# A change to a kernel

A Trainium2 kernel in Tile. Each change is traced through the code before it is run; then its result is given, and at the end why.

## The inputs

From the reference program:

~~~python
D_MODEL = 1024
BATCH = 1
SEQ = 512
DEPTH = 2
N_A = DEPTH // 2
N_B = DEPTH - N_A
HEAD_DIM = 64
MEM_LEN = 256
N_MEM_HEADS = 4
MEM_WIDTH = N_MEM_HEADS * HEAD_DIM
MIX_WIDTH = D_MODEL - MEM_WIDTH
CONV_CH = MIX_WIDTH
CONV_WIDTH = 31
N_FOX_HEADS = MIX_WIDTH // HEAD_DIM
D_FF = 2816
FFN_CONV_WIDTH = 3
BLOCK_Q = 128
RMS_EPS = 1e-6
LN_EPS = 1e-5
GRID_W = 64
CHUNK = 128
Q_BLOCK = 128
D_A = D_MODEL // 2
H_A = 8
HD_A = D_A // H_A
D_B = D_MODEL // 2
H_B = D_B // HEAD_DIM
KV_HEADS = 2
Q_PER_KV = H_B // KV_HEADS
D_KV = KV_HEADS * HEAD_DIM
ROPE_AXIS_DIM = HEAD_DIM // 2
ROPE_THETA = 10000.0
EPS = 1e-6
SPLITS = (D_A, D_A, D_A, D_B, D_KV, D_KV, D_B)
D_IN = sum(SPLITS)
D_MIX = D_A + D_B
_drawn_inputs = setup_inputs
def setup_inputs(seed=0):
    out = dict(first_inputs(seed))
    for name, value in second_inputs(seed + 1).items():
        if name != "x":
            out[name + "_2"] = value
    return out
def setup_inputs(seed=0):
    import zlib
    import numpy as np
    out = dict(_drawn_inputs(seed))
    spreads = {}
    factors = {'ln_b': 2.724, 'g_mem': 6.029, 'ln_a_b_2': 3.948, 'q_norm_g_2': 8.0, 'k_norm_g_2': 8.0}
    for name, (base, spread) in spreads.items():
        noise = np.random.default_rng([zlib.crc32(name.encode()), seed]).standard_normal(out[name].shape)
        drawn = base * np.exp(spread * noise) if base else spread * noise
        out[name] = __import__('jax').numpy.asarray(drawn.astype(out[name].dtype))
    for name, factor in factors.items():
        out[name] = (out[name] * factor).astype(out[name].dtype)
    return out
~~~

## The kernel

This version passes the check below. Parts that the changes do not touch are left out, as marked.

~~~python
from collections import deque
from contextlib import ExitStack
import concourse.bass as bass
import concourse.tile as tile
from concourse import mybir
from concourse._compat import with_exitstack
F32 = mybir.dt.float32
F32R = mybir.dt.float32r
I32 = mybir.dt.int32
AF = mybir.ActivationFunctionType
ALU = mybir.AluOpType
AX = mybir.AxisListType
ENG = mybir.EngineType
S = 512
D = 1024
KD = 8
MEM = 256
DFF = 2816
NP = DFF // 128
CH = 768
TAPS = 31
STEPS = 6
TAP0 = 4 * STEPS
NT = TAPS - TAP0
VW = S + 32
VAW = 256 + 12
RMS_EPS = 1e-6
LN_EPS = 1e-5
GROUPS = [list(range(0, 6)), list(range(6, 12)), list(range(12, 17)), list(range(17, 22))]
def ffn_steps():
    steps, todo = [], []
    for g, pairs in enumerate(GROUPS):
        for n, i in enumerate(pairs):
            steps.append(("pair", i))
            if n >= 1:
                steps += todo[:3]
                todo = todo[3:]
        steps += todo
        todo = [("down", g, m) for m in range(8)]
    return steps + todo
def weight_plan():
    plan = []
    def add(*names, cols=1024):
        plan.extend((n, cols) for n in names)
    for i in range(3):
        add(f"ga.{i}", f"gg.{i}")
# ... lines 47 to 51 left out
    for l in range(2):
# ... lines 53 to 61 left out
        for st in ffn_steps():
            if st[0] == "pair":
                add(f"ug{l}.{st[1]}", f"uv{l}.{st[1]}")
            else:
                add(f"dn{l}.{st[1]}.{st[2]}", cols=128 * len(GROUPS[st[1]]))
    for l in range(2):
        add(f"bk{l}")
        add(*[f"bq{l}.{t}" for t in range(4)])
        add(*[f"bw{l}.{c}" for c in range(4)])
        add(f"bv{l}", f"bh{l}.0", f"bh{l}.1", f"bh{l}.2", f"ws{l}", f"bh{l}.3")
        add(*[f"bu{l}.{t}" for t in range(4)])
        add(*[f"bg{l}.{t}" for t in range(4)])
        add(*[f"bo{l}.{m}" for m in range(8)])
    offs, at = {}, 0
    for name, cols in plan:
        offs[name] = (at, cols)
        at += 128 * cols
    return plan, offs, at
PLAN, OFFS, WTOTAL = weight_plan()
ORDER = [n for n, _ in PLAN]
PCOLS = [
    ("g_mix", 16), ("b_glu", 12), ("w_dw_a", 6 * NT), ("b_dw_a", 6), ("ln_g", 6), ("ln_b", 6),
    ("g_kv", 8), ("b_f", 1), ("fq", 3), ("fk", 3), ("g_mem", 8), ("g_ffn", 16), ("w_dw_f", 2 * 44 * 3), ("b_dw_f", 88),
    ("g_final", 8), ("pre_g", 16), ("post_g", 16), ("qn", 2), ("kn", 2), ("onehot", 12), ("sel", 2),
    ("lng2", 8), ("lnb2", 8),
]
POFF, _at = {}, 0
for _n, _w in PCOLS:
    POFF[_n] = (_at, _w)
    _at += _w
PTOTAL = _at
OPB = 34
YB = 16
FOXS = (3,)
WRAW = 3
WLO = 3
WHI = 4
THB = 4
GF = 2
WARM = 16
VB = 3
SUBS = 4
@with_exitstack
def two_blocks_kernel(ctx: ExitStack, tc: tile.TileContext, xT, memT, wflat, params, ident_d, mask_d,
                      rope, sbrow, pgrow, out):
    nc = tc.nc
    V, A, G, T = nc.vector, nc.scalar, nc.gpsimd, nc.tensor
    gp = ctx.enter_context(tc.tile_pool(name="gp", bufs=1))
    pp = ctx.enter_context(tc.tile_pool(name="pp", bufs=1, space=bass.MemoryType.PSUM))
    def op(dt=F32R, n="op"):
        return gp.tile([128, 512], dt, tag="op", name=n, bufs=OPB)
    def ps(tag, bufs):
        return pp.tile([128, 512], F32, tag=tag, name=tag, bufs=bufs)
    def ps_mm():
        return ps("mm", 4)
    def ps_s():
        return ps("s", 2)
    def ps_t():
        return ps("t", 2)
    def small(shape, n, bufs=4):
        return gp.tile(shape, F32, tag=n, name=n, bufs=bufs)
    prm = gp.tile([128, PTOTAL], F32, name="prm")
    gmix = gp.tile([128, 16], F32, name="gmix")
    ident = gp.tile([128, 128], F32, name="ident")
    identr = gp.tile([128, 128], F32R, name="identr")
    maskr = gp.tile([128, 128], F32R, name="maskr")
    mraw = op(F32, "mraw")[:, :128]
    ones = gp.tile([128, 128], F32, name="ones")
    onesr = gp.tile([128, 128], F32R, name="onesr")
    gfp = gp.tile([128, 8], F32, name="gfp")
    qg8 = gp.tile([128, 2], F32, name="qg8")
    x = [gp.tile([128, S], F32, name=f"x{k}") for k in range(KD)]
    def P(name, i=0, w=1):
        if name == "g_mix":
            return gmix[:, i:i + w]
        o = POFF[name][0] + i
        return prm[:, o:o + w]
    def tt(o, a, b, f):
        V.tensor_tensor(out=o, in0=a, in1=b, op=f)
    def stt(o, a, s, b, f0, f1):
        V.scalar_tensor_tensor(out=o, in0=a, scalar=s, in1=b, op0=f0, op1=f1)
    def ts(o, a, s1, f0, s2=None, f1=None):
        if f1 is None:
            V.tensor_scalar(out=o, in0=a, scalar1=s1, scalar2=None, op0=f0)
        else:
            V.tensor_scalar(out=o, in0=a, scalar1=s1, scalar2=s2, op0=f0, op1=f1)
    def act(o, a, f, **k):
        A.activation(out=o, in_=a, func=f, **k)
    def f32(ap):
        return ap.bitcast(F32)
    def mm(o, l, r, start, stop):
        T.matmul(out=o, lhsT=l, rhs=r, start=start, stop=stop)
    def mm3(o, lh, ll, rh, rl, start, stop):
        mm(o, lh, rh, start, False)
        mm(o, lh, rl, False, False)
        mm(o, ll, rh, False, stop)
# ... lines 158 to 160 left out
    def later(n, fn):
        delayed.append((clock[0] + n, fn))
    def tick():
        clock[0] += 1
        while delayed and min(d[0] for d in delayed) <= clock[0]:
            i = min(range(len(delayed)), key=lambda j: delayed[j][0])
            delayed.pop(i)[1]()
        if back:
            back.popleft()()
    def flush():
        while delayed:
            i = min(range(len(delayed)), key=lambda j: delayed[j][0])
            delayed.pop(i)[1]()
    def drain():
        while back or delayed:
            tick()
    def run(gen, n=None):
        for _ in gen:
            tick()
            if n is not None:
                n -= 1
                if n == 0:
                    return False
        return True
    def chain(gens):
        for g in gens:
            yield from g
    def split(src, hi, lo, n=0):
        A.copy(hi, src)
        if n:
            later(n, lambda: tt(lo, src, f32(hi), ALU.subtract))
        else:
            tt(lo, src, f32(hi), ALU.subtract)
    def split_scaled(src, s, hi, lo, n=0):
        act(hi, src, AF.Copy, scale=s)
        if n:
            later(n, lambda: stt(lo, src, s, f32(hi), ALU.mult, ALU.subtract))
        else:
            stt(lo, src, s, f32(hi), ALU.mult, ALU.subtract)
    wat = {"dma": 0, "split": 0}
    raws, parts = {}, {}
    def wdma_to(i):
        while wat["dma"] <= min(i, len(ORDER) - 1):
            n = wat["dma"]
            off, c = OFFS[ORDER[n]]
            raws[n] = gp.tile([128, 1024], F32, tag="wraw", name="wraw", bufs=WRAW)
            nc.sync.dma_start(out=raws[n][:, :c], in_=wflat[off:off + 128 * c].rearrange("(p c) -> p c", p=128))
            wat["dma"] += 1
    def wsplit_to(i):
        while wat["split"] <= min(i, len(ORDER) - 1):
            n = wat["split"]
            wdma_to(n)
            if ORDER[n][:2] in ("cd", "ws"):
                return
            c = OFFS[ORDER[n]][1]
            raw = raws.pop(n)
            hi = gp.tile([128, 1024], F32R, tag="whi", name="whi", bufs=WHI)
            lo = gp.tile([128, 1024], F32R, tag="wlo", name="wlo", bufs=WLO)
            split(raw[:, :c], hi[:, :c], lo[:, :c])
            parts[n] = hi, lo
            wat["split"] += 1
            wdma_to(n + 2)
    def raw_weights(name):
        i = ORDER.index(name)
        assert wat["split"] == i
        wdma_to(i + 2)
        wat["split"] += 1
        return raws.pop(i)
    def weights(name):
        i = ORDER.index(name)
        wsplit_to(i)
        return i, parts.pop(i)
    def mt(name, ops, evac, ks=None, ahead=2):
        i, (hi, lo) = weights(name)
        o = ps_mm()
        n = len(ops)
        w = ops[0][0].shape[-1]
        for e, k in enumerate(ks or range(n)):
            c = slice(k * 128, (k + 1) * 128)
            mm3(o[:, :w], hi[:, c], lo[:, c], ops[k][0], ops[k][1], e == 0, e == n - 1)
            if e == 1:
                wsplit_to(i + ahead)
            yield
        evac(o)
    def mts(names, ops, evacs):
        ws = []
        for n in names:
            i, w = weights(n)
            ws.append(w)
        os = [ps_mm() for _ in names]
        for k in range(KD):
            c = slice(k * 128, (k + 1) * 128)
            for (hi, lo), o in zip(ws, os):
                mm3(o, hi[:, c], lo[:, c], ops[k][0], ops[k][1], k == 0, k == KD - 1)
            yield
        wsplit_to(i + 2)
        for e, o in zip(evacs, os):
            e(o)
    def token_major(names, ops, width, per, evac, ahead=2):
        nb = ops[0][0].shape[-1] // 128
        os = [ps_mm() for _ in range(nb)]
# ... lines 262 to 273 left out
        for t in range(nb):
            evac(t, os[t])
    def token_blocks(names, ops, width, per, evac):
        ws = []
        for n in names:
# ... lines 279 to 292 left out
    def colsum(srcs, rhs, w=1):
        nb = srcs[0].shape[-1] // 128
        o = ps_t()
        ov = o[:, :nb * len(srcs) * w].rearrange("p (b s w) -> p b s w", b=nb, w=w)
        for s, src in enumerate(srcs):
            for b in range(nb):
                mm(ov[:, b, s, :], src[:, b * 128:(b + 1) * 128], rhs, True, True)
        return ov
    def rsqrt(o, v):
        n = v.shape[-1]
        i = gp.tile([128, 40], I32, tag="rsi", name="rsi", bufs=1)[:, :n]
        t = gp.tile([128, 40], F32, tag="rst", name="rst", bufs=1)[:, :n]
        ts(i, v.bitcast(I32), 1, ALU.logical_shift_right)
        ts(o.bitcast(I32), i, -1.0, ALU.mult, float(0x5F3759DF), ALU.add)
        for _ in range(3):
            tt(t, o, o, ALU.mult)
            stt(t, t, -0.5, v, ALU.mult, ALU.mult)
            stt(o, t, 1.5, o, ALU.add, ALU.mult)
    def spread_a(r, w=128):
        nb = r.shape[1]
        R = gp.tile([128, 4, 128], F32, tag="spread", name="spread", bufs=1)
        V.tensor_copy(R[:, :nb, :].rearrange("p b (g w) -> p b g w", w=w),
                      r.unsqueeze(3).to_broadcast([128, nb, 128 // w, w]))
        return R, nb
    def spread_b(Rn, dst):
        R, nb = Rn
        o = ps_t()
        for b in range(nb):
            T.transpose(out=o[:, b * 128:(b + 1) * 128], in_=R[:, b, :], identity=ident)
        A.copy(dst, o[:, :nb * 128])
    def rb_tile():
        return gp.tile([128, S], F32, tag="rb", name="rb", bufs=1)
    class Sq:
        def __init__(self, n=S, tag="ss"):
            self.ss = gp.tile([128, n], F32, tag=tag, name=tag, bufs=1)
            self.n = n
            self.first = True
        def add(self, src, n=0, **k):
            if self.first:
                act(self.ss, src, AF.Square, **k)
                self.first = False
                return
            q = gp.tile([128, S], F32, tag="sq", name="sq", bufs=2)[:, :self.n]
            act(q, src, AF.Square, **k)
            if n:
                later(n, lambda: tt(self.ss, self.ss, q, ALU.add))
            else:
                tt(self.ss, self.ss, q, ALU.add)
    class Norm:
        def __init__(self, sq, d=D, eps=RMS_EPS):
            self.sq, self.d, self.eps = sq, d, eps
        def a(self):
            c = colsum([self.sq.ss], ones[:, 0:1])[:, :, 0, 0]
            n = c.shape[-1]
            v = small([128, 4], "var")
            self.r = small([128, 4], "rs4")
            ts(v[:, :n], c, 1.0 / self.d, ALU.mult, self.eps, ALU.add)
            rsqrt(self.r[:, :n], v[:, :n])
            self.R = spread_a(self.r[:, :n].unsqueeze(2))
        def b(self, dst=None):
            self.rb = rb_tile() if dst is None else dst
            spread_b(self.R, self.rb)
    def feed(k, gname, gi, sq=None, h=None, n=0):
        h = h or (op(), op())
        split_scaled(x[k], P(gname, gi + k), h[0], h[1], n)
        if sq is not None:
            sq.add(x[k], n)
        return h
    def residual(hs, sq, gname, gi):
        def done(m, o):
            tt(x[m], x[m], o, ALU.add)
            hs.append(feed(m, gname, gi, sq, None, 1))
        return done
    HALVES = ((slice(0, 64), slice(64, 128)), (slice(64, 128), slice(0, 64)))
    def stack_hi(src, tiles, dup):
        for hh, (r, o) in enumerate(HALVES):
            t = tiles[2 * hh] if dup else tiles[hh]
            A.copy(t[r], src[r])
            if dup:
                A.copy(t[o], src[r])
    def stack_lo(src, tiles, dup):
        for hh, (r, o) in enumerate(HALVES):
            if dup:
                h, l = tiles[2 * hh], tiles[2 * hh + 1]
                tt(l[r], src[r], f32(h[r]), ALU.subtract)
                A.copy(l[o], f32(l[r]))
            else:
                t = tiles[hh]
                tt(t[o], src[r], f32(t[r]), ALU.subtract)
    class Pair:
        def __init__(self, wp, nks, value, mask, sink):
            self.wp, self.nks, self.value, self.mask, self.sink = wp, nks, value, mask, sink
            self.nj = nks[-1] // 128
            self.scale = None
        def begin(self):
            self.sums = small([128, 8], "sums", 3)
            self.p = [[None] * 4 for _ in range(2)]
            self.t, self.turned = [None] * 2, [None] * 2
        def scores(self, hh, i):
            nk = self.nks[i]
            self.s = ps_s()
            q = slice(i * 128, (i + 1) * 128)
            terms = self.terms[hh]
            for a, (st, mv) in enumerate(terms):
                mm(self.s[:, :nk], st[:, q], mv[:, :nk], a == 0, a == len(terms) - 1 and not self.mask)
            if self.mask:
                mm(self.s[:, nk - 128:nk], identr, maskr, False, True)
        def maxima(self, hh, i):
            self.nm = small([128, 1], "nmx")
            V.reduce_max(out=self.nm, in_=self.s[:, :self.nks[i]], axis=AX.X, negate=True)
            if self.scale:
                tt(self.nm, self.nm, self.scale(hh, i), ALU.mult)
        def exps(self, hh, i):
            nk = self.nks[i]
            p = self.wp.tile([128, nk], F32, tag=f"p{i}", name=f"p{i}", bufs=3)
            self.p[hh][i] = p
            c = 4 * hh + i
            act(p, self.s[:, :nk], AF.Exp, bias=self.nm, scale=self.scale(hh, i) if self.scale else 1.0,
                accum_out=self.sums[:, c:c + 1])
        def first(self, j):
            return next(i for i, nk in enumerate(self.nks) if nk > j * 128)
        def turn(self, hh, j):
            i0 = self.first(j)
            self.t[hh] = ps_t()
            for i in range(i0, 4):
                T.transpose(out=self.t[hh][:, (i - i0) * 128:(i - i0 + 1) * 128],
                            in_=self.p[hh][i][:, j * 128:(j + 1) * 128], identity=ident)
        def turn_out(self, hh, j):
            w = (4 - self.first(j)) * 128
            th = self.wp.tile([128, S], F32, tag="th", name="th", bufs=THB)[:, :w]
            if hh == 0:
                A.copy(th, self.t[hh][:, :w])
            else:
                V.tensor_copy(th, self.t[hh][:, :w])
            self.turned[hh] = th
        def product(self, j):
            if j == 0:
                self.o = ps_mm()
            v = self.value(j)
            i0 = self.first(j) * 128
            for hh, (r, _) in enumerate(HALVES):
                mm(self.o[r, i0:], v[:, r], self.turned[hh], j == 0, j == self.nj - 1)
        def sums_a(self):
            ri = small([128, 8], "rinv", 2)
            V.reciprocal(out=ri, in_=self.sums)
            self.R = spread_a(ri.rearrange("p (h b) -> p b h", h=2), 64)
        def sums_b(self):
            self.rb = self.wp.tile([128, S], F32, tag="arb", name="arb", bufs=1)
            spread_b(self.R, self.rb)
        def finish(self):
            on = self.wp.tile([128, S], F32, tag="on", name="on", bufs=1)
            tt(on, self.o, self.rb, ALU.mult)
            self.sink(on)
# ... lines 446 to 480 left out
            def value(j, t=t):
                c = slice(j * 256 + t * 128, j * 256 + (t + 1) * 128)
                return vs[:, c]
            def sink(on, t=t):
                outs[t] = (op(), op())
                split(on, outs[t][0], outs[t][1], 1)
            p = Pair(wp, [256] * 4, value, False, sink)
            def prep(p=p, t=t):
                qd = [qd_tile() for _ in range(4)]
                stack_hi(qs[t], qd, True)
                stack_lo(qs[t], qd, True)
                p.terms = [[(qd[2 * hh + a], ks[t][:, hh * 256:(hh + 1) * 256]) for a in range(2)]
                           for hh in range(2)]
# ... lines 494 to 497 left out
    wp0 = ln0.enter_context(tc.tile_pool(name="l0", bufs=1, reuse_waits="tile"))
    dp = ln0.enter_context(tc.tile_pool(name="dram", bufs=1, space=bass.MemoryType.DRAM))
    part = ExitStack()
    wp = part.enter_context(tc.tile_pool(name="l0a", bufs=1, reuse_waits="tile"))
# ... lines 502 to 518 left out
    sq = Sq()
    norm = Norm(sq)
# ... lines 521 to 523 left out
    mrb = wp0.tile([128, MEM], F32, name="mrb")
    def mem_feed(c):
        hi, lo = op(), op()
        for a in range(2):
            cs = slice(a * MEM, (a + 1) * MEM)
            m_sq.add(mem_raw[c][:, cs])
            split_scaled(mem_raw[c][:, cs], P("g_mem", 2 * c + a), hi[:, cs], lo[:, cs])
            mem_ops.append((hi[:, cs], lo[:, cs]))
# ... lines 532 to 536 left out
    def load(i):
        raws4[i] = wp0.tile([128, 4, VW - 4], F32, tag="vr", name="vr", bufs=3)
        for r in range(4):
            nc.gpsimd.dma_start(out=raws4[i][32 * r:32 * r + 32, :, :],
                                in_=parked[i].rearrange("(g c) n -> c g n", g=4)[:, :, r:r + VW - 4])
# ... lines 542 to 556 left out
    def last_taps(i, v):
        def tap(n):
            if n == 0:
                vc.append(op(F32, "vc"))
            y = vc[i]
            src, w = v[:, TAP0 + n:TAP0 + n + S], P("w_dw_a", i * NT + n)
            if n == 0:
                act(y, src, AF.Identity, scale=w, bias=P("b_dw_a", i))
            else:
                stt(y, src, w, y, ALU.mult, ALU.add)
        taps.extend([lambda n=n: tap(n) for n in range(NT)])
    centre = {}
    vq = Sq()
    def centre_c():
        centre["c"] = colsum([vc[0]], ones[:, 0:1])[:, :, 0, 0]
    def centre_a():
        mu = small([128, 4], "mu")
        ts(mu, centre["c"], 1.0 / 128, ALU.mult)
        centre["R"] = spread_a(mu.unsqueeze(2))
    def centre_b():
        centre["b"] = op(F32, "mub")
        spread_b(centre["R"], centre["b"])
    def centred(i):
        tt(vc[i], vc[i], centre["b"], ALU.subtract)
        if i == 0:
            moments(0)
    def moments(i):
        vq.add(vc[i])
        if i:
            tt(vs, vs if i > 1 else vc[0], vc[i], ALU.add)
    def gated(i, oa, og):
        v = wp0.tile([128, VW], F32, tag="v", name="v", bufs=VB)
        V.memset(v[:, :30], 0.0)
        V.memset(v[:, S + 30:], 0.0)
        g = wp0.tile([128, S], F32, tag="gg", name="gg", bufs=1)
# ... lines 592 to 595 left out
        d = dp.tile([128, VW], F32, tag="vd", name="vd", bufs=6)
# ... lines 597 to 607 left out
        for _ in range(WARM):
# ... lines 609 to 614 left out
        ws = [weights(n)[1] for n in ("ga.0", "gg.0")]
# ... lines 616 to 645 left out
    back.extend([lambda c=c: mem_feed(c) for c in range(4)])
# ... lines 647 to 650 left out
    def gate(i):
        pair = []
        yield from mt(f"ga.{i}", h, pair.append)
        yield from mt(f"gg.{i}", h, pair.append)
        gated(i, *pair)
# ... lines 656 to 660 left out
    def mem_key(l):
        def evac(o):
            kf = wp0.tile([128, MEM], F32, tag="mkf", name="mkf", bufs=2)
            tt(kf, o[:, :MEM], mrb, ALU.mult)
            kt = op()
            memk[l].append(kt)
            t = [kt[:, :MEM], kt[:, MEM:]]
            later(28 * l, lambda: stack_hi(kf, t, False))
            later(28 * l + 1, lambda: stack_lo(kf, t, False))
        return evac
    def mem_value(l, ahead=2):
        def evac(t, o):
            cs = slice(t * 256, (t + 1) * 256)
            act(memv[l][:, cs], o[:, :256], AF.Copy, scale=m_norm.r[:, t:t + 1])
        return token_major([f"mv{l}.{c}" for c in range(2)], mem_ops, 256, 4, evac, ahead)
    def queries(to, alloc, nm):
        def evac(o):
            q = alloc()
            stt(q, o, 0.125, nm.rb, ALU.mult, ALU.mult)
            to.append(q)
        return evac
    qs = []
    to_q = queries(qs, lambda: wp0.tile([128, S], F32, tag="qm", name="qm", bufs=2), norm)
# ... lines 684 to 692 left out
    def fill(n, s):
        if n == 0 and s == 4:
            pairs[1].prep()
        if taps:
            taps.popleft()()
        run(gates, GF)
    attention(pairs, fill)
    for _ in gates:
# ... lines 701 to 704 left out
    with tc.manual_schedule():
# ... lines 706 to 720 left out
        R = spread_a(dm.unsqueeze(2))
# ... lines 722 to 729 left out
        R = spread_a(r.unsqueeze(2))
# ... lines 731 to 737 left out
        hs, sq = [], Sq()
        done = residual(hs, sq, "g_ffn", 0)
        gen = mts(["o0.0", "o0.1"], mixed, [lambda o, m=m: done(m, o) for m in range(2)])
        def normed(i):
            if i >= SUBS:
                tt(vc[i], vc[i], dmb, ALU.subtract)
            stt(vc[i], vc[i], P("ln_g", i), lnb, ALU.mult, ALU.mult)
            act(vc[i], vc[i], AF.Silu, bias=P("ln_b", i))
            hl = op(), op()
            A.copy(hl[0], vc[i])
            mixed.append(hl)
        def normed_lo(i):
            hl = mixed[2 + i]
            tt(hl[1], vc[i], f32(hl[0]), ALU.subtract)
# ... lines 752 to 768 left out
    def ffn(l, h, sq, done):
        with tc.tile_pool(name=f"ffn{l}", bufs=1, reuse_waits="tile") as wp:
# ... lines 771 to 773 left out
            def half(i, hf, o):
                wn = ("ug", "uv")[hf]
                w = POFF["w_dw_f"][0] + (l * 44 + hf * NP + i) * 3
                u = wp.tile([128, S], F32, tag=wn, name=wn, bufs=2)
                y = wp.tile([128, S], F32, tag="y" + wn, name="y" + wn, bufs=2)
# ... lines 779 to 781 left out
                def taps():
                    stt(y[:, 1:], u[:, :S - 1], prm[:, w + 1:w + 2], y[:, 1:], ALU.mult, ALU.add)
                    stt(y[:, 2:], u[:, :S - 2], prm[:, w:w + 1], y[:, 2:], ALU.mult, ALU.add)
                    if hf == 0:
                        act(y, y, AF.Silu, bias=P("b_dw_f", l * 44 + i))
                        return
                    stt(y, y, P("b_dw_f", l * 44 + NP + i), ys[i, 0], ALU.add, ALU.mult)
                    ops[i] = [wp.tile([128, S], F32R, tag="yop", name="yop", bufs=YB) for _ in range(2)]
                    split(y, ops[i][0], ops[i][1], 1)
# ... lines 791 to 816 left out
    h, sq1 = [], Sq()
    ffn(0, hs, sq, residual(h, sq1, "g_mix", 8))
    with tc.tile_pool(name="l1", bufs=1, reuse_waits="tile") as wp:
        norm = Norm(sq1)
        qs, hold = [], []
        to_q = queries(qs, lambda: wp.tile([128, S], F32, tag="qm", name="qm", bufs=2), norm)
# ... lines 823 to 825 left out
        gen = mt("qm1.1", h, to_q)
# ... lines 827 to 830 left out
        Q = []
        to_Q = queries(Q, lambda: op(F32, "qf"), norm)
        def last_query():
            for k, _ in enumerate(mt("q.5", h, to_Q)):
                feed(k, "g_kv", 0, None, h[k], 1)
                yield
        qgen = chain([mt(f"q.{t}", h, to_Q) for t in range(5)] + [last_query()])
        def qd_tile():
            return wp.tile([128, S], F32R, tag="qd", name="qd", bufs=6)
# ... lines 840 to 842 left out
        def fill(n, s):
            if n == 0 and s == 4:
                pairs[1].prep()
            run(qgen, 2)
# ... lines 847 to 849 left out
        y = wp.tile([128, S], F32, tag="th", name="fy", bufs=THB)
        e = wp.tile([128, S], F32, tag="th", name="fe", bufs=THB)
        u = wp.tile([128, S], F32, tag="th", name="fu", bufs=THB)
        cum = wp.tile([128, S], F32, tag="th", name="fc", bufs=THB)
        ch = wp.tile([128, S], F32R, tag="p3", name="ch", bufs=3)
        st = wp.tile([128, S], F32, name="st")
        kx = [wp.tile([128, S], F32R, name=f"kx{i}") for i in range(4)]
        fr = gp.tile([128, 4, 128], F32, tag="spread", name="spread", bufs=1)
        V.memset(fr, 0.0)
        def gates():
            o = ps_t()
            for b in range(4):
                T.transpose(out=o[:, b * 128:(b + 1) * 128], in_=fr[:, b, :], identity=ident)
            ts(y, o, P("b_f"), ALU.add)
            stt(e, y, -1.0, y, ALU.mult, ALU.min)
            act(e, e, AF.Exp)
        def logs():
            ts(u, e, 1.0, ALU.add)
            stt(e, u, -1.0, e, ALU.add, ALU.subtract)
            act(u, u, AF.Ln)
        def sums():
            tt(u, u, e, ALU.subtract)
            stt(y, y, 0.0, u, ALU.min, ALU.subtract)
            V.memset(e, 1.0)
            V.tensor_tensor_scan(out=cum, data0=e, data1=y, initial=0.0, op0=ALU.mult, op1=ALU.add)
            A.copy(ch, cum)
            tt(cum, cum, f32(ch), ALU.subtract)
        def rows():
            for n, o in (("fq", st), ("fk", y)):
                ts(o, f32(ch), P(n, 1), ALU.mult, P(n, 0), ALU.add)
                stt(o, cum, P(n, 2), o, ALU.mult, ALU.add)
            for i, t in enumerate(kx):
                r = HALVES[i % 2][1]
                A.copy(t[r], y[r])
        val = [[None] * 2 for _ in range(3)]
        def value(c):
            def evac(t, o):
                if t % 2 == 0:
                    val[c][t // 2] = op(F32, "val")
                cs = slice((t % 2) * 256, (t % 2) * 256 + 256)
                act(val[c][t // 2][:, cs], o[:, :256], AF.Copy, scale=norm.r[:, t:t + 1])
                if c == 0:
                    ts(fr[:, t, :].rearrange("p (g w) -> p g w", w=16)[:, :, :12],
                       o[:, 256:VAW].unsqueeze(1).to_broadcast([128, 8, 12]), norm.r[:, t:t + 1], ALU.mult)
            return evac
# ... lines 895 to 900 left out
        K = []
        def key(o):
            kf = wp.tile([128, S], F32, tag="qm", name="kf", bufs=2)
            tt(kf, o, norm.rb, ALU.mult)
            K.append(kf)
# ... lines 906 to 910 left out
        def fox(p):
            def value(j):
                c = (j % 2) * 256 + (p % 2) * 128
                return val[p // 2][j // 2][:, c:c + 128]
            def sink(on):
                mixed.append((op(), op()))
                split(on, *mixed[-1], 1)
            pair = Pair(wp, [128, 256, 384, 512], value, True, sink)
            def prep():
                ks = [wp.tile([128, S], F32R, tag="ks", name="ks", bufs=4) for _ in range(2)]
# ... lines 921 to 942 left out
        for _ in pairs[0].prep():
            pass
        nexts = {}
        hs, sq = [], Sq()
        done = residual(hs, sq, "g_ffn", 8)
        outk = []
        ogen = mts(["o1.0", "o1.1"], mixed, [lambda o, m=m: done(m, o) for m in range(2)])
        def fill(n, s):
            p = n + 1
            if s == 0 and p < 6:
                nexts[p] = pairs[p].prep()
            if run(kgen, 2 if s in FOXS and n < 5 else 1):
                if n >= 5 and len(outk) < 6:
                    outk.append(next(ogen))
                tick()
            if p in nexts:
                next(nexts[p], None)
        attention(pairs, fill)
        flush()
        run(ogen)
    for m in range(2, 8):
        run(mt(f"o1.{m}", mixed, lambda o: done(m, o)))
    h, sq1, sq2 = [], Sq(), Sq(tag="ss2")
    def final(m, o):
        tt(x[m], x[m], o, ALU.add)
        hl = (op(), op())
        split_scaled(x[m], gfp[:, m:m + 1], hl[0], hl[1], 1)
        sq1.add(x[m], 1)
        sq2.add(x[m], 2, scale=P("g_final", m))
        h.append(hl)
    ffn(1, hs, sq, final)
    class NormTwo:
        def a(self):
            c = colsum([sq1.ss, sq2.ss], ones[:, 0:1])[:, :, :, 0]
            v = small([128, 4], "var")
            rf = small([128, 4], "rs4")
            ts(v, c[:, :, 0], 1.0 / D, ALU.mult, RMS_EPS, ALU.add)
            rsqrt(rf, v)
            v = small([128, 4], "var")
            r = small([128, 4], "rs4")
            ts(v, c[:, :, 1], 1.0 / D, ALU.mult)
            tt(v, v, rf, ALU.mult)
            tt(v, v, rf, ALU.mult)
            ts(v, v, RMS_EPS, ALU.add)
            rsqrt(r, v)
            tt(r, r, rf, ALU.mult)
            self.r, self.rf = r, rf
            self.R = spread_a(r.unsqueeze(2))
        def b(self):
            self.rb = rb_tile()
            spread_b(self.R, self.rb)
            self.R = spread_a(self.rf.unsqueeze(2))
        def c(self):
            self.rbf = wp.tile([128, S], F32, name="rbf")
            spread_b(self.R, self.rbf)
    for l in range(2):
        with tc.tile_pool(name=f"b{l}", bufs=1, reuse_waits="tile") as wp:
            def work(tag, bufs=1, dt=F32):
                return wp.tile([128, S], dt, tag=tag, name=tag, bufs=bufs)
            cos, sin = work("cos"), work("sin")
            sbt = wp.tile([128, 4, 128], F32, name="sbt")
            nc.sync.dma_start(out=cos, in_=rope[:, :S])
            nc.sync.dma_start(out=sin, in_=rope[:, S:])
            nc.sync.dma_start(out=sbt, in_=sbrow[l].rearrange("p (t i) -> p t i", t=4))
            norm = NormTwo() if l == 0 else Norm(sq1)
            sqs, Qs, kd = [], [], []
            kraw = []
            def turned(qg, dst, dup):
                d = {}
                def s0():
                    d["sw"] = work("sw", 2)
                    V.stream_shuffle(out=d["sw"], in_=qg, mask=[(j + 16) % 32 for j in range(32)])
                def s1():
                    tt(qg, qg, cos, ALU.mult)
                    tt(d["sw"], d["sw"], sin, ALU.mult)
                def s2():
                    tt(qg, qg, d["sw"], ALU.add)
                    d["t"] = [op() for _ in range(4 if dup else 2)]
                    dst.append(d["t"])
                    stack_hi(qg, d["t"], dup)
                def s3():
                    stack_lo(qg, d["t"], dup)
                return [s0, s1, s2, s3]
            def squares(o):
                q = op(F32, "rsq")
                act(q, o, AF.Square)
                sqs.append(q)
            def key(o):
                raw = op(F32, "raw")
                act(raw, o, AF.Copy, scale=P("kn", l))
                squares(o)
                kraw.append(raw)
            def query(o):
                raw = op(F32, "raw")
                act(raw, o, AF.Copy, scale=qg8[:, l:l + 1])
                squares(o)
                back.extend(turned(raw, Qs, False))
            if l == 0:
                run(mt("bk0", h, key))
                flush()
                norm.a()
                for t in range(4):
                    run(mt(f"bq0.{t}", h, query))
                    if t == 0:
                        norm.b()
                    if t == 1:
                        norm.c()
            else:
                gen = mts([f"bk{l}", f"bq{l}.0", f"bq{l}.1"], h, [key, query, query])
                for k in range(KD + 1):
                    if k < KD:
                        update(k)
                    if k:
                        update_lo(k - 1)
                        next(gen)
                next(gen, None)
                norm.a()
                run(mt(f"bq{l}.2", h, query))
                norm.b()
                run(mt(f"bq{l}.3", h, query))
            fac = small([128, 4, 10], "fac", 1)
            fr = small([128, 4, 10], "fr", 1)
            def head_norms():
                c = colsum(sqs, P("sel", 0, 2), 2)
                r2 = small([128, 4], "r2", 1)
                tt(r2, norm.r, norm.r, ALU.mult)
                ts(fac, c.rearrange("p b s w -> p b (s w)"), 1.0 / 64, ALU.mult)
                tt(fac, fac, r2.unsqueeze(2).to_broadcast([128, 4, 10]), ALU.mult)
                ts(fac, fac, RMS_EPS, ALU.add)
                rsqrt(fr.rearrange("p b s -> p (b s)"), fac.rearrange("p b s -> p (b s)"))
                tt(fac, fr, norm.r.unsqueeze(2).to_broadcast([128, 4, 10]), ALU.mult)
            def key_scale():
                R = spread_a(fac[:, :, 0:2], 64)
                f = work("sw", 2)
                def s1():
                    spread_b(R, f)
                def s2():
                    tt(kraw[0], kraw[0], f, ALU.mult)
                return [s1, s2] + turned(kraw[0], kd, True)
            va = []
            mv4 = small([128, 4, 2], "mv4", 1)
            rv4 = small([128, 4], "rv4", 1)
            rs4 = small([128, 4], "rn4", 1)
            def gate_value(t, o):
                v = wp.tile([128, S], F32, tag=f"p{t}", name="va", bufs=3)
                va.append(v)
                act(v, o, AF.Copy, scale=norm.r[:, t:t + 1])
                def stats():
                    bs = small([128, 6], "bs")
                    V.bn_stats(out=bs, in_=v)
                    V.bn_aggr(out=mv4[:, t, :], in_=bs)
                back.append(stats)
            def gate_scale():
                ts(rv4, mv4[:, :, 1], RMS_EPS, ALU.add)
                rsqrt(rs4, rv4)
            def gate_norm(t):
                ts(va[t], va[t], mv4[:, t, 0:1], ALU.subtract, rs4[:, t:t + 1], ALU.mult)
            gen = token_major([f"bw{l}.{c}" for c in range(4)], h, 512, 2, gate_value)
            run(gen, 3)
            head_norms()
            back.extend(key_scale())
            run(gen)
            back.append(gate_scale)
            back.extend([lambda t=t: gate_norm(t) for t in range(4)])
            vv = []
            def attn_value(o):
                vt = work("vt")
                tt(vt, o, norm.rb, ALU.mult)
                def turn():
                    o = ps_t()
                    for b in range(4):
                        T.transpose(out=o[:, b * 128:(b + 1) * 128], in_=vt[:, b * 128:(b + 1) * 128], identity=ident)
                    vv.append(op(F32, "vv"))
                    A.copy(vv[0], o)
                later(2, turn)
            run(mt(f"bv{l}", h, attn_value))
            gb = []
            def gate_b(o):
                g = op(F32, "gate")
                tt(g, o, norm.rb, ALU.mult)
                act(g, g, AF.Silu)
                gb.append(g)
            z = []
            def spatial():
                w = raw_weights(f"ws{l}")
                o = ps_mm()
                ov = o.rearrange("p (t i) -> p t i", t=4)
                for t in range(4):
                    for e, r in enumerate(HALVES[0]):
                        c = (2 * t + e) * 128
                        mm(ov[r, t, :], ones[:, :64], w[:, c:c + 128], True, True)
                for t in range(4):
                    stt(sbt[:, t, :], ov[:, t, :], P("lnb2", 4 * l + t), sbt[:, t, :], ALU.mult, ALU.add)
                yield
                for t in range(4):
                    z.append(op(F32, "z"))
                    o = ps_mm()
                    for cc in range(4):
                        for e, r in enumerate(HALVES[0]):
                            c = (2 * t + e) * 128
                            mm(o[r, cc * 128:(cc + 1) * 128], va[cc][:, t * 128 + e * 64:t * 128 + e * 64 + 64],
                               w[:, c:c + 128], True, True)
                    stt(z[t].rearrange("p (c i) -> p c i", c=4), o.rearrange("p (c i) -> p c i", c=4),
                        P("lng2", 4 * l + t), sbt[:, t, :].unsqueeze(1).to_broadcast([128, 4, 128]),
                        ALU.mult, ALU.add)
                    yield
            for t in range(4):
                if t == 3:
                    while back:
                        tick()
                    run(spatial())
                run(mt(f"bh{l}.{t}", h, gate_b))
# ... lines 1155 to 1157 left out
            def gate_u(t):
                def evac(o):
                    u = work("u")
                    tt(u, o, norm.rb, ALU.mult)
                    tt(z[t], z[t], u, ALU.mult)
                return evac
            def gate_a(t):
                def evac(o):
                    g = work(f"g{t}") if t > 1 else work(("cos", "sin")[t])
                    tt(g, o, norm.rb, ALU.mult)
                    ga.append(g)
                return evac
            def finish_a(t):
                act(ga[t], ga[t], AF.Silu)
                tt(z[t], z[t], ga[t], ALU.mult)
                ya[t] = (op(), op())
                split(z[t], ya[t][0], ya[t][1], 1)
            pairs = []
            for t in range(4):
                def value(j):
                    cs = slice(j * 128, (j + 1) * 128)
                    return vv[0][:, cs]
                def sink(on, t=t):
                    tt(on, on, gb[t], ALU.mult)
                    yb[t] = (op(), op())
                    split(on, yb[t][0], yb[t][1], 1)
                p = Pair(wp, [512] * 4, value, False, sink)
                p.terms = [[(Qs[t][hh], kd[0][2 * hh + a]) for a in range(2)] for hh in range(2)]
                p.scale = lambda hh, i, t=t: fac[:, i, 2 * t + 2 + hh:2 * t + 3 + hh]
                pairs.append(p)
            jobs = chain([mt(f"bu{l}.{t}", h, gate_u(t)) for t in range(4)]
                         + [mt(f"bg{l}.{t}", h, gate_a(t)) for t in range(4)])
            if l == 0:
                for k in range(KD):
                    back.append(lambda k=k: stt(x[k], x[k], P("g_final", k), norm.rbf, ALU.mult, ALU.mult))
            def fill(n, s):
                if run(jobs, 2):
                    tick()
                if n == 4 and s < 4:
                    if s == 0:
                        run(jobs)
                    finish_a(s)
            attention(pairs, fill)
            drain()
            kin = [4, 5, 6, 0, 1, 2, 3, 7]
            ops = ya + yb
            if l == 0:
                sq, sq1 = Sq(), Sq()
                og, h = [], []
                def out_tile(m):
                    def evac(o):
                        g = op(F32, "og")
                        sq.add(o, 1)
                        act(g, o, AF.Copy, scale=P("post_g", m))
                        og.append(g)
                    return evac
                for m in range(8):
                    run(mt(f"bo0.{m}", ops, out_tile(m), kin))
                flush()
                post = Norm(sq)
                post.a()
                post.b()
                def update(k):
                    tt(og[k], og[k], post.rb, ALU.mult)
                    tt(x[k], x[k], og[k], ALU.add)
                    h.append((op(), op()))
                    act(h[k][0], x[k], AF.Copy, scale=P("pre_g", 8 + k))
                def update_lo(k):
                    stt(h[k][1], x[k], P("pre_g", 8 + k), f32(h[k][0]), ALU.mult, ALU.subtract)
                    sq1.add(x[k])
                continue
            pg = [op(F32, "pg") for _ in range(2)]
            for hf in range(2):
                nc.sync.dma_start(out=pg[hf], in_=pgrow[:, hf * 512:(hf + 1) * 512])
                ts(pg[hf], pg[hf], -1.0 / 8192, ALU.mult)
            xt = [work(f"p{i % 4}", 3) for i in range(8)]
            for t in range(4):
                for hf in range(2):
                    o = ps_t()
                    for k in range(4):
                        T.transpose(out=o[:, k * 128:(k + 1) * 128], in_=x[4 * hf + k][:, t * 128:(t + 1) * 128],
                                    identity=ident)
                    A.copy(xt[2 * t + hf], o)
            og = [[None] * 2 for _ in range(4)]
            osq = small([128, 8], "osq", 1)
            def out_half(hf, t, o):
                c = 2 * t + hf
                j = gp.tile([128, S], F32, tag="sq", name="sq", bufs=2)
                act(j, o, AF.Square, accum_out=osq[:, c:c + 1])
                og[t][hf] = work("sw", 2) if hf else op(F32, "og")
                tt(og[t][hf], o, pg[hf], ALU.mult)
            def out_rows(t):
                r, q = small([128, 1], "or"), small([128, 1], "oq")
                v = osq[:, 2 * t + 1:2 * t + 2]
                ts(v, v, 1.0 / D, ALU.mult, osq[:, 2 * t:2 * t + 1], ALU.add)
                i = small([128, 1], "ov").bitcast(I32)
                ts(i, v.bitcast(I32), 1, ALU.logical_shift_right)
                ts(r.bitcast(I32), i, -1.0, ALU.mult, float(0x5F3759DF), ALU.add)
                for c in (3.0, 12.0, 768.0):
                    ts(q, r, r, ALU.mult, v, ALU.mult)
                    ts(r, q, c, ALU.subtract, r, ALU.mult)
                for hf in range(2):
                    g = og[t][hf]
                    stt(g, g, r, xt[2 * t + hf], ALU.mult, ALU.add)
                    nc.sync.dma_start(out=out[t * 128:(t + 1) * 128, hf * 512:(hf + 1) * 512], in_=g)
            ops = [ops[k] for k in kin]
            run(token_major([f"bo1.{c}" for c in range(4)], ops, 512, 2, lambda t, o: out_half(0, t, o)))
            ws = []
            for c in range(4):
                i = ORDER.index(f"bo1.{4 + c}")
                if i in parts:
                    hi, lo = parts.pop(i)
                    ws += [(hi[:, k * 512:(k + 1) * 512], lo[:, k * 512:(k + 1) * 512]) for k in range(2)]
                    continue
                wdma_to(i)
                raw = raws.pop(i)
                wdma_to(i + 2)
                for kk in range(2):
                    hl = op(), op()
                    split(raw[:, kk * 512:(kk + 1) * 512], hl[0], hl[1])
                    ws.append(hl)
            for t in range(4):
                ts(osq[:, 2 * t:2 * t + 1], osq[:, 2 * t:2 * t + 1], 1.0 / D, ALU.mult, RMS_EPS, ALU.add)
            with tc.manual_schedule():
                for t in range(4):
                    b = slice(t * 128, (t + 1) * 128)
                    o = ps_mm()
                    for k in range(KD):
                        mm3(o, ops[k][0][:, b], ops[k][1][:, b], ws[k][0], ws[k][1], k == 0, k == KD - 1)
                    out_half(1, t, o)
                    out_rows(t)
def _layout(inputs):
    import numpy as np
    a = {k: np.asarray(v) for k, v in inputs.items()}
    def ktile(w):
        k, m = w.shape
        return w.reshape(k // 128, 128, m).transpose(1, 0, 2).reshape(128, -1)
# ... lines 1295 to 1325 left out
    for l in range(2):
# ... lines 1327 to 1331 left out
        for i in range(NP):
            c[f"ug{l}.{i}"] = ktile(wu[:, i * 128:(i + 1) * 128])
            c[f"uv{l}.{i}"] = ktile(wu[:, DFF + i * 128:DFF + (i + 1) * 128])
        for g, pairs in enumerate(GROUPS):
            rows = wd[pairs[0] * 128:(pairs[-1] + 1) * 128]
            for m in range(8):
# ... lines 1338 to 1362 left out
    def cols(v):
        return v.reshape(-1, 128).T
# ... lines 1365 to 1371 left out
    p["b_f"] = np.tile(np.concatenate([a["b_f"], np.zeros(4, f)]), 8)[:, None]
    p["fq"] = np.tile(np.repeat(np.array([[1, 0, 0], [1, 0, 0], [0, 1, 0], [0, 0, 1]], f), 16, axis=0), (2, 1))
    p["fk"] = np.tile(np.repeat(np.array([[0, -1, 0], [0, 0, -1], [1, 0, 0], [1, 0, 0]], f), 16, axis=0), (2, 1))
# ... lines 1375 to 1397 left out
def kernel(**inputs):
# ... lines 1399 to 1405 left out
    for name, v in _layout(inputs).items():
        v = _np.ascontiguousarray(v)
        arrays[f"in_{name}_dram"] = v
        args.append(nc.dram_tensor(f"in_{name}_dram", v.shape, _mybir.dt.from_np(v.dtype), kind="ExternalInput").ap())
    args.append(nc.dram_tensor("out_0_dram", (S, D), _mybir.dt.float32, kind="ExternalOutput").ap())
# ... lines 1411 to 1415 left out
~~~

## The check

Each version is built for the chip and then run in the instruction-level simulator with its race detector on. The run must end, and the outputs must be finite and agree with the reference within bounds. A version can fail by a data race, a semaphore race, a deadlock, NaN or inf, wrong values, a read of memory that it has not written, or a refusal by the build. The simulator fills memory that was never written with NaN and refuses most reads of bytes that still belong to an earlier tile. Tile gives a tile its slot at its first write; tiles of one tag take their slots in the order in which the code first writes them, while other ready work may be reordered; a deadlock over slots is found when the kernel is built.

## Change 1, to the kernel above

~~~diff
--- before.py
+++ after.py
@@ -101,6 +101,9 @@
 WARM = 16
 VB = 3
 SUBS = 4
+NHT = 3
+NPRE = 0
+TURN = 4
 @with_exitstack
 def two_blocks_kernel(ctx: ExitStack, tc: tile.TileContext, xT, memT, wflat, params, ident_d, mask_d,
                       rope, sbrow, pgrow, out):
@@ -1048,14 +1051,35 @@
                     if t == 1:
                         norm.c()
             else:
-                gen = mts([f"bk{l}", f"bq{l}.0", f"bq{l}.1"], h, [key, query, query])
-                for k in range(KD + 1):
-                    if k < KD:
-                        update(k)
-                    if k:
-                        update_lo(k - 1)
-                        next(gen)
-                next(gen, None)
+                with tc.manual_schedule():
+                    for m in range(8 - NHT, 8):
+                        out_half(m, cuts[0])
+                    turn = out_norm(cuts[0])
+                    for m in range(8 - NHT, 8):
+                        out_half(m, cuts[1])
+                        if m == 8 - NHT:
+                            turn()
+                            update(0, cuts[0])
+                    turn = out_norm(cuts[1])
+                    ws = []
+                    for n in ("bk1", "bq1.0", "bq1.1"):
+                        ws.append(weights(n)[1])
+                    os = [ps_mm() for _ in ws]
+                    for cs in cuts:
+                        for k in range(KD):
+                            if k < KD - 1:
+                                update(k + 1, cs)
+                            update_lo(k, cs)
+                            c = slice(k * 128, (k + 1) * 128)
+                            for (hi, lo), o in zip(ws, os):
+                                mm3(o[:, cs], hi[:, c], lo[:, c], h[k][0][:, cs], h[k][1][:, cs], k == 0, k == KD - 1)
+                            if cs is cuts[0] and k == TURN:
+                                turn()
+                        if cs is cuts[0]:
+                            update(0, cuts[1])
+                wsplit_to(ORDER.index("bq1.1") + 2)
+                for e, o in zip((key, query, query), os):
+                    e(o)
                 norm.a()
                 run(mt(f"bq{l}.2", h, query))
                 norm.b()
@@ -1202,7 +1226,7 @@
             kin = [4, 5, 6, 0, 1, 2, 3, 7]
             ops = ya + yb
             if l == 0:
-                sq, sq1 = Sq(), Sq()
+                sq, sq1 = Sq(), Sq(tag="ss2")
                 og, h = [], []
                 def out_tile(m):
                     def evac(o):
@@ -1211,20 +1235,49 @@
                         act(g, o, AF.Copy, scale=P("post_g", m))
                         og.append(g)
                     return evac
-                for m in range(8):
+                for m in range(8 - NHT):
                     run(mt(f"bo0.{m}", ops, out_tile(m), kin))
                 flush()
-                post = Norm(sq)
-                post.a()
-                post.b()
-                def update(k):
-                    tt(og[k], og[k], post.rb, ALU.mult)
-                    tt(x[k], x[k], og[k], ALU.add)
-                    h.append((op(), op()))
-                    act(h[k][0], x[k], AF.Copy, scale=P("pre_g", 8 + k))
-                def update_lo(k):
-                    stt(h[k][1], x[k], P("pre_g", 8 + k), f32(h[k][0]), ALU.mult, ALU.subtract)
-                    sq1.add(x[k])
+                cuts = (slice(0, 256), slice(256, 512))
+                ws = []
+                for m in range(8 - NHT, 8):
+                    i, w = weights(f"bo0.{m}")
+                    ws.append(w)
+                wsplit_to(i + NPRE)
+                og.extend([op(F32, "og") for _ in range(NHT)])
+                rb = rb_tile()
+                def out_half(m, cs):
+                    o = ps_mm()[:, :256]
+                    hi, lo = ws[m - 8 + NHT]
+                    for e, k in enumerate(kin):
+                        c = slice(k * 128, (k + 1) * 128)
+                        mm3(o, hi[:, c], lo[:, c], ops[k][0][:, cs], ops[k][1][:, cs], e == 0, e == KD - 1)
+                        tick()
+                    q = gp.tile([128, S], F32, tag="sq", name="sq", bufs=2)[:, :256]
+                    act(q, o, AF.Square)
+                    tt(sq.ss[:, cs], sq.ss[:, cs], q, ALU.add)
+                    act(og[m][:, cs], o, AF.Copy, scale=P("post_g", m))
+                def out_norm(cs):
+                    class Half:
+                        ss = sq.ss[:, cs]
+                    norm = Norm(Half)
+                    norm.a()
+                    return lambda: norm.b(rb[:, cs])
+                def update(k, cs):
+                    if len(h) == k:
+                        h.append((op(), op()))
+                    tt(og[k][:, cs], og[k][:, cs], rb[:, cs], ALU.mult)
+                    tt(x[k][:, cs], x[k][:, cs], og[k][:, cs], ALU.add)
+                    act(h[k][0][:, cs], x[k][:, cs], AF.Copy, scale=P("pre_g", 8 + k))
+                    ss = sq1.ss[:, cs]
+                    if k == 0:
+                        act(ss, x[k][:, cs], AF.Square)
+                        return
+                    q = gp.tile([128, S], F32, tag="sq", name="sq", bufs=2)[:, :256]
+                    act(q, x[k][:, cs], AF.Square)
+                    G.tensor_tensor(out=ss, in0=ss, in1=q, op=ALU.add)
+                def update_lo(k, cs):
+                    stt(h[k][1][:, cs], x[k][:, cs], P("pre_g", 8 + k), f32(h[k][0][:, cs]), ALU.mult, ALU.subtract)
                 continue
             pg = [op(F32, "pg") for _ in range(2)]
             for hf in range(2):
~~~

### Trace

1. Hunks in order.
- Constants: NHT=3, NPRE=0, TURN=4.
- The l=1 opening replaces `mts` with a manual block. It holds six `out_half` calls, two `out_norm` calls, the splits of bk1, bq1.0 and bq1.1, and three "mm" banks filled in two 256-column passes. The evacuations follow the block.
- `sq1` moves to tag "ss2".
- At the l=0 end only bo0.0 to bo0.4 go through `mt`. bo0.5 to bo0.7 are kept in `ws`, og grows by 3, `rb` is made, and the helpers now take a column slice. The sum of squares after k=0 moves to GpSimd.

2. Names. `out_half`, called at l=1, reads `ws`, `ops`, `kin`, `og` and `sq` from the kernel function. `ws = []` comes only after the last `out_half(m, cuts[1])`. `ops` is next assigned at the l=1 tail. Nothing printed between rebinds `sq`, `h` or `og`; the l=1 lists are `sqs, Qs, kd`. `out_norm` binds its own `norm`, so the outer `norm = Norm(sq1)` survives. In `class Half`, `sq` and `cs` come from enclosing functions, which is legal. `cs is cuts[0]` compares tuple elements by identity and holds on the first pass. Lines 1155 to 1157 are left out and evidently start lists such as ya and yb; `ops` is already a separate list made by `ya + yb`.

3. Weight slots, WHI=4 and WLO=3. `mt("bo0.4")` splits ahead to bo0.6 at e==1, so the lo tiles are 4, 5, 6: three. bo0.7 then takes the lo slot of 4, whose last matmuls are already in the code. Held: hi 5, 6, 7 and lo 5, 6, 7. `wsplit_to(i + 0)` adds nothing. Would bk1's lo wait on something later? It is split after `out_half(7, cuts[1])`, so the lo slot of 5 is freed by an earlier instruction. bq1.0 and bq1.1 take those of 6 and 7. `wsplit_to(... + 2)` for bq1.2 and bq1.3 stands after all matmuls on `ws`. The raws are bo0.7, bk1, bq1.0 (three), and bq1.1's load is written in the code only after bk1's split. No cycle here.

4. Tag "op", 34 slots. At the l=1 start `ops` holds 16 and og 8 (five written, three first written in `out_half(5..7, cuts[0])`), so 24. The l=0 h was last read by `jobs`; Qs, kd, gb, z and vv were used up by the attention and drain. `update(0, cuts[0])` adds h[0] hi for 25, with its lo first written only at k=0 of the pass. After `out_half(7, cuts[1])` the 16 ops slots free, and h grows to 16 beside og 8: 24. First-write order is og5, og6, og7, h0 hi, h1 hi, h0 lo, and so on. h1 hi goes ahead of h0 lo, but the old loop also ran `update(k)` before `update_lo(k - 1)`, and with about ten slots free neither has to wait.

5. Tags with one slot. "ss" holds sq.ss, which lives until the second `out_norm`, while sq1.ss is written from `update(0, cuts[0])`. On one shared slot the two would block each other, but `Sq(tag="ss2")` separates them. The earlier ss2 tile was last read in `NormTwo.a`. "rb": the l=0 `norm.rb` has its last readers before the tail; the new rb is first written by the first `turn()` and last read by `update(7, cuts[1])`; `norm.b()` makes its successor later. "spread": R for cut 0 is read by `turn()` after `out_half(5, cuts[1])`, before `out_norm(cuts[1])` writes a new R. That R is read at k==4 of pass 0, before `norm.a()`. Each reader precedes the next writer.

6. Widths. `colsum` on 256 columns gives nb=2, `c` is [128,2], `self.r[:, :2]` feeds `spread_a` with nb=2, and `spread_b` copies `o[:, :256]` into `rb[:, cs]`, 256 wide. All agree.

7. Is sq.ss complete when reduced? Adds 0 to 4 cover 512 columns, and the delayed ones are run by `flush()`. Adds 5, 6, 7 per half stand before the matching `out_norm`. sq1.ss: per half, k=0 writes a Square and k=1 to 7 add. k=7 comes from `if k < KD - 1: update(k + 1, cs)` at k=6. `norm.a()` reads all 512 columns after both passes. `first` stays True, but no one calls `sq1.add` on it afterwards.

8. Trips by hand. Pass 0: k=0 runs update(1), update_lo(0), then nine matmuls; k=4 runs `turn()`, filling `rb[:, 256:]`; k=7 only update_lo(7). Then `update(0, cuts[1])`: len(h)=8, so nothing is appended, and rb's upper half was written at k=4. Pass 1 repeats on columns 256 to 511. Each half of x and og is updated exactly once. The x rescaling queued in `back` is done by `drain()`.

9. PSUM. In os[0], pass 0 accumulates columns 0 to 255 over k=0..7 and ends. Pass 1's `k == 0` start clears the written bits of the whole bank. Does that spoil the first half? The Trainium skill's PSUM page says only bits are cleared, not data, and that a cleared group is harmed only if it still has accumulation to come. Group 0 has none. The three outputs are separate tiles, and two live tiles never share a bank. `out_half` uses one group per tile. "mm" has 4 banks: at most three os tiles remain beside a finished half tile whose evacuation is already in the code. The evacuations of os follow every write.

10. GpSimd operands. `ss` and `q` are both fp32 in SBUF, never PSUM. The GPSIMD page warns that consecutive Pool instructions are no barrier between cores; here each core reads and rewrites its own 16 partitions, and Tile also generates the semaphores between ACT's q, the add, and the next use of the "sq" slot (bufs=2). `norm.a()`'s matmul reads the same tile and is tracked too.

11. Manual order. Could an engine queue wait on something behind it? Transposes in `turn()` need vector work emitted in `out_norm`, earlier. Pass matmuls at k need h[k], emitted just before. bk1's splits precede their matmuls; weight loads stand before their splits. Every wait points backwards. `tick()` inside `out_half` finds `back` and `delayed` empty after `drain()` and `flush()`. The block's builder treatment is not printed, though the kernel already traces `mts` work inside one.

12. Removed block: `mts` gave the same three accumulations, the wsplit by +2 and three evacuations; all are restated. Space: no tag or larger shape is added. The `mm3` operands stay F32R, written by ACT or VectorE into F32R tiles.

13. Weighing. No fault followed from the printed lines. The riskiest access is os[0][:, 0:256] read after pass 1's start in the same bank; the completed first group and the clearing of bits alone close it. Next is the overlap of sq.ss with sq1.ss, closed by `Sq(tag="ss2")`. The forecast is that the version should pass, with residual doubt over unseen lines and slot handling in the manual block.

Verdict before the run: it passes the check (chance of passing: 86 in 100).

### Result

The version passed the check.

## Why change 1 passed

A near version deadlocked:

~~~text
DeadlockException: Deadlock detected!
Tile wraw_11804 (needed by I-11805, InstDMACopy from kernel.py::210) is waiting for a slot of tag 'wraw' (without tag= or offset=, a tile's tag is its name) of pool 'gp' (bufs=3); all of that tag's slots are held by wraw_11521, wraw_11550, wraw_11798.
Tile ss_11367 (needed by I-11714, InstActivation from kernel.py::152) is waiting for a slot of tag 'ss' (without tag= or offset=, a tile's tag is its name) of pool 'gp' (bufs=1); all of that tag's slots are held by ss_11366.
If the tiles on a line above must be live at the same time, raise bufs= for their tag or give some of them another tag.
  line 1464, in kernel: with _tile.TileContext(nc) as tc:
~~~

From that version to this one:

~~~diff
--- before.py
+++ after.py
@@ -1227,5 +1227,5 @@
             ops = ya + yb
             if l == 0:
-                sq, sq1 = Sq(), Sq()
+                sq, sq1 = Sq(), Sq(tag="ss2")
                 og, h = [], []
                 def out_tile(m):
~~~

The riskiest place is the one-slot tag "ss". `out_norm` takes its column sum from `sq.ss`, and its second call comes after all of `out_half(m, cuts[1])`. Yet `update(0, cuts[0])` already runs `act(ss, x[k][:, cs], AF.Square)` into `sq1.ss` after the first of those three half tiles. Both tiles are therefore live together, and `sq, sq1 = Sq(), Sq(tag="ss2")` gives `sq1` another slot. The former "ss2" tile had its last reader in `NormTwo.a`.

The near version differs only in that line. Its message says ss_11367, needed by an InstActivation, waits while ss_11366 holds the single slot. These are likely `sq1.ss` and `sq.ss`. In the manual order that Square stands ahead of the remaining ScalarE Squares of `out_half`, which must feed `sq.ss` before its last read, so the slot cannot come free. The wraw line is likely a consequence: the later splits' `A.copy` stand behind the blocked activation, so their raw tiles stay held.

Before the change one tag sufficed, because `post.a()` read `sq.ss` before any `sq1.add`. The rule comes from the code's `bufs=1` and from the message.

The trace in hindsight. The forecast was right. Step 5 decided it: it named the overlap of `sq.ss` and `sq1.ss` and quoted `Sq(tag="ss2")`, exactly what the near version lacks. Recounted: 16 `ops` tiles and 8 `og` tiles make 24 of 34 "op" slots; three weights give nine matmuls per k; three lo tiles fill WLO. Step 11's claim that every wait points backwards holds only because of the separate tag. The result settles, for the build and simulator, the doubts over unseen lines and slot handling in the manual block. The bank reuse in step 9 rests on the PSUM rule that only bits are cleared; its behaviour on a chip was not run.

To carry over. When a change splits a reduction into column halves and starts the next accumulator before the last half of the old one is reduced, check whether both accumulators share a `bufs=1` tag, most of all under a manual order where the new tile's first write stands ahead of the old tile's last read.
